# A change to a kernel

A Trainium2 kernel in raw Bass. Each change is traced through the code before it is run; then its result is given, and at the end why.

## The inputs

From the reference program:

~~~python
D_MODEL = 1024
BATCH = 1
SEQ = 512
DEPTH = 1
CTX_LEN = 256
GRID_W = 64
D_MIX = D_MODEL
HEAD_DIM = 64
ATT_HEADS = 8
ATT_KV_HEADS = 2
GQA_GROUP = ATT_HEADS // ATT_KV_HEADS
D_ATT = ATT_HEADS * HEAD_DIM
D_ATT_KV = ATT_KV_HEADS * HEAD_DIM
ATT_SCALE = HEAD_DIM ** -0.5
ROPE_THETA = 10000.0
ROPE_PAIRS = HEAD_DIM // 4
Q_BLOCK = 128
RWKV_HEADS = 8
RWKV_HEAD = 64
D_RWKV = RWKV_HEADS * RWKV_HEAD
D_DECAY_LORA = 64
D_AAA_LORA = 64
D_GATE_LORA = 128
D_RWKV_IN = 3 * D_RWKV + D_DECAY_LORA + D_AAA_LORA + D_GATE_LORA
D_IN = D_ATT + 2 * D_ATT_KV + D_RWKV_IN
ATT_CUTS = (D_ATT, D_ATT + D_ATT_KV, D_ATT + 2 * D_ATT_KV)
RWKV_CUTS = (D_RWKV, 2 * D_RWKV, 3 * D_RWKV, 3 * D_RWKV + D_DECAY_LORA,
             3 * D_RWKV + D_DECAY_LORA + D_AAA_LORA)
N_EXPERTS = 16
CAPACITY_FACTOR = 2
D_EXPERT = D_MODEL
N_MOD = 6
LN_EPS = 1e-5
RMS_EPS = 1e-6
GN_EPS = 64e-5
L2_EPS = 1e-12
ALPHA = (2.0 * DEPTH) ** 0.25
BETA = (8.0 * DEPTH) ** -0.25
DEPTH_2 = 2
N_HEADS_DIL = 6
def setup_inputs(seed=0):
    out = dict(first_inputs(seed))
    for name, value in second_inputs(seed + 1).items():
        if name != "x":
            out[name + "_2"] = value
    return out
def setup_inputs(seed=0):
    import zlib
    import numpy as np
    out = dict(_drawn_inputs(seed))
    spreads = {}
    factors = {'q_gain': 8.0,
     'k_gain': 8.0,
     'decay_up': 8.0,
     'lnx_g': 4.031,
     'lnx_b': 8.0,
     'diff_subln_gain_2': 4.851}
    for name, (base, spread) in spreads.items():
        noise = np.random.default_rng([zlib.crc32(name.encode()), seed]).standard_normal(out[name].shape)
        drawn = base * np.exp(spread * noise) if base else spread * noise
        out[name] = __import__('jax').numpy.asarray(drawn.astype(out[name].dtype))
    for name, factor in factors.items():
        out[name] = (out[name] * factor).astype(out[name].dtype)
    return out
~~~

## The kernel

This version passes the check below. Parts that the changes do not touch are left out, as marked.

~~~python
from contextlib import ExitStack
import math
import numpy as np
import concourse.bass as bass
from concourse import mybir
F32 = mybir.dt.float32
F32R = mybir.dt.float32r
ALU = mybir.AluOpType
ACT = mybir.ActivationFunctionType
AX = mybir.AxisListType
P = 128
D = 1024
KD = D // P
T, TC = 512, 256
NT, NTC = T // P, TC // P
NTA = NT + NTC
NALL = T + TC
HD = 64
NH, NKV = 8, 2
NE, CAP = 16, 64
NRW = 14
FF = 2816
NF = FF // P
# ... lines 24 to 27 left out
RING = 4
NEG = -1.0e30
def constants():
    t = np.arange(P)
    ident = np.eye(P, dtype=np.float32)
# ... lines 33 to 61 left out
    before = np.zeros((P, NT, T), np.float32)
    for i in range(NT):
        before[:, i] = (np.arange(T)[None, :] < (i * P + t)[:, None])
    slots = np.tile(np.arange(CAP, dtype=np.float32), (P, 1))
# ... lines 66 to 74 left out
    bias = np.concatenate([dil, dif])
    sufneg = -(s >= q).astype(np.float32)
    sb = np.stack([sufneg, -np.ones((P, P), np.float32), (s < q).astype(np.float32)], 1)
    rows = np.repeat(np.eye(NE, dtype=np.float32)[:, :, None], P, 2)
# ... lines 79 to 81 left out
class Marks:
    def __init__(self, known, final):
        self.known, self.now, self.final, self.sems = known, {}, final, {}
    def past(self, *key):
        lane, n = self.known.get(key, ("pe", 0))
        assert not self.final or key in self.known, key
        return self.sems[lane], n
class Lane:
    def __init__(self, name, engine, sem, marks):
        self.name, self.engine, self.sem, self.marks = name, engine, sem, marks
        self.wait_ge = engine.wait_ge
        self.n = 0
    def did(self, ins, *key):
        self.n += 1
        if key:
            self.marks.now[key] = (self.name, self.n)
    def name_last(self, *key):
        self.marks.now[key] = (self.name, self.n)
    def own(self):
        return self.sem, self.n
def build(nc, a, out, known, final, upto, debug):
    ctx = ExitStack()
    marks = Marks(known, final)
    with ctx:
        def sem(name):
            return ctx.enter_context(nc.semaphore(name))
        ARENA = 53208
# ... lines 109 to 121 left out
        banks = ctx.enter_context(nc.psum_tensor("banks", [P, 8, 512], F32))
# ... lines 123 to 136 left out
        class Stack:
            def __init__(self, at, end=ARENA):
                self.at, self.end = at, end
            def take(self, *shape):
                r = region(self.at, *shape)
                self.at += int(np.prod(shape))
                assert self.at <= self.end, ("arena", self.at, self.end)
                return r
# ... lines 145 to 153 left out
        ring_full = [sem(f"ring_full{i}") for i in range(RING)]
        small_in = [sem(f"small_in{i}") for i in range(40)]
        stored = sem("stored")
        past = marks.past
        V, S, TE, G = nc.vector, nc.scalar, nc.tensor, nc.gpsimd
        views = {"final_x": None}
        def program(l_):
            me = l_
            n_loads, smalls, stages = [0], {}, []
# ... lines 163 to 177 left out
            def stream(src, shape):
                n, v = stream_many([(shape, src)])
                return n, v[0]
# ... lines 181 to 184 left out
            def small(key, pairs, after=None):
                smalls[key] = (small_in[len(smalls)], 16 * len(pairs))
                if me.name == "sp":
                    if after:
                        for e in ("pe", "act", "dve", "pool"):
                            me.wait_ge(*past("end", after, e))
                    for dst, src in pairs:
                        me.engine.dma_start(dst, src).then_inc(smalls[key][0], 16)
            def stage(name, fence=True, **fns):
                if me.name == "sp":
                    stages.append(name)
                    return
                fn = fns.get(me.name)
                if fn is not None:
                    if stages and fence:
                        for other in ("pe", "act", "dve", "pool"):
                            me.wait_ge(*past("end", stages[-1], other))
                    fn(me)
                me.name_last("end", name, me.name)
                stages.append(name)
            def split(l, name, v, unit, depth):
                x_, lo, hi, n = unit
                if l is act:
# ... lines 208 to 211 left out
                    l.did(S.activation(hi, x_, ACT.Copy).then_inc(l.sem, 1), name, "hi", v)
# ... lines 213 to 220 left out
            def products(name, groups, act_extra=None, dve_extra=None, pool_fn=None, units=(), depth=2, fence=True, before=None):
# ... lines 222 to 225 left out
                def f_pe(l):
                    for i, g in enumerate(groups):
                        if i >= 8:
                            l.wait_ge(*past(name, "read", i - 8))
                        for n in g.get("loads", ()):
                            l.wait_ge(ring_full[n[0] % RING], n[1])
                        for k in g.get("have", ()):
                            l.wait_ge(*smalls[k])
# ... lines 234 to 239 left out
                        for j, m in enumerate(ms):
                            if m[0] == "t":
                                ins = TE.transpose(m[1](bank), m[2], m[3])
                            else:
                                ins = TE.matmul(m[1](bank), m[2], m[3], start=m[4], stop=m[5])
                        l.did(ins.then_inc(l.sem, 1), name, "made", i)
# ... lines 246 to 272 left out
            def copy_out(dst, view=lambda b: b):
                def read(l, bank):
                    if l is act:
                        l.did(S.activation(dst, view(bank), ACT.Copy).then_inc(l.sem, 1))
                    else:
                        l.did(V.tensor_copy(dst, view(bank)).then_inc(l.sem, 1))
                return read
            def acc(view, pairs):
                n = len(pairs)
                return [("m", view, x, y, i == 0, i == n - 1) for i, (x, y) in enumerate(pairs)]
            def halves(i):
                return "act" if i % 2 else "dve"
            ident = keep.take(P)
            ones = keep.take(P)
            mixT_at = keep.at
            mixT = keep.take(8, T)
            small("const", [(ident, a["k_ident"])])
            gt1 = keep.take(D)
            gt2 = keep.take(D)
            modcol = keep.take(48, 2)
            stats = keep.take(256)
            base = keep.branch()
            def norm_stage(name, src, dst, tiles, need, affine=None, into=None):
                st = stats[:, 0:tiles * 12].rearrange("p (a b c) -> p a b c", b=2, c=6)
                mv = stats[:, 80:80 + 2 * tiles].rearrange("p (a b) -> p a b", b=2)
                sd = stats[:, 100:100 + tiles]
                rs = stats[:, 110:110 + tiles]
                def f_dve(l):
                    for k in need:
                        l.wait_ge(*smalls[k])
# ... lines 303 to 309 left out
                    l.did(V.tensor_scalar(sd, mv[:, :, 1], LN_EPS, None, ALU.add).then_inc(l.sem, 1), name, "var")
# ... lines 311 to 313 left out
                    for i in range(tiles):
                        l.did(V.tensor_scalar(dst(i), src(i), mv[:, i, 0:1], rs[:, i:i + 1], ALU.subtract, ALU.mult).then_inc(l.sem, 1))
                    if affine:
                        g, b = affine
                        l.wait_ge(*l.own())
                        for i in range(tiles):
                            l.did(V.tensor_tensor(dst(i), dst(i), g, ALU.mult).then_inc(l.sem, 1), name, "gained", i)
                def f_act(l):
                    l.wait_ge(*past(name, "var"))
                    l.did(S.activation(rs, sd, ACT.Sqrt).then_inc(l.sem, 1), name, "sd")
                def f_pool(l):
                    if affine:
                        for i in range(tiles):
                            l.wait_ge(*past(name, "gained", i))
                            l.did(G.tensor_tensor(dst(i), dst(i), affine[1], ALU.add).then_inc(l.sem, 1))
# ... lines 329 to 380 stand in the diff
                    def read(l, bank, k=k):
                        v = bank[:, 0:n_tiles * P]
                        if col is None:
                            if l is act:
                                l.did(S.activation(dst_of(k), v, ACT.Copy).then_inc(l.sem, 1))
                            else:
                                l.did(V.tensor_copy(dst_of(k), v).then_inc(l.sem, 1))
                        else:
                            sc, sh = col(k)
                            if l is act:
                                l.did(S.activation(dst_of(k), v, ACT.Identity, bias=sh, scale=sc).then_inc(l.sem, 1))
                            else:
                                l.did(V.tensor_scalar(dst_of(k), v, sc, sh, ALU.mult, ALU.add).then_inc(l.sem, 1))
                    gs.append({"by": halves(k), "read": read, "mms": [
# ... lines 395 to 422 stand in the diff
                        l.did(G.memset(pb[:, i, c:c + 1], 0.0).then_inc(l.sem, 1))
            def cols_read(l, bank):
                l.did(V.tensor_copy(cols[:, 0:34], bank[:, 0:34]).then_inc(l.sem, 1))
                l.wait_ge(*l.own())
# ... lines 427 to 437 stand in the diff
            ctx_hi = in_r(m.at, KD, TC)
            m.take(KD, TC)
            hi_at = m.at
            m.take(2, 2048)
            h_lo = in_hT_r(w_in_hT, KD, NALL)
            h_hi_of = lambda k, t0, t1: (in_mix_r(mixT_at, KD, T)[:, k, t0:t1] if t1 <= T else ctx_hi[:, k, t0 - T:t1 - T])
            h_parts = lambda k, t0, t1: (h_hi_of(k, t0, t1), h_lo[:, k, t0:t1])
            def split_h(l):
                for i in range(4):
                    ks = slice(2 * i, 2 * i + 2)
                    for j, (t0, t1, hi) in enumerate(((0, T, in_mix_r(mixT_at, KD, T)), (T, NALL, ctx_hi))):
                        split(l, "w_in_h", 2 * i + j, (hT[:, ks, t0:t1], h_lo[:, ks, t0:t1], hi[:, ks, :], None), 2 * KD)
            groups, units = [], []
            def unit(c0, width):
                n = ws[c0 // 512][0]
                o, at_, u = c0 % 512, (n[0] % RING) * SLOT, len(units)
                hi = in_r(hi_at + (u % 2) * 2048, KD, width)
                lo = ring_r(at_, KD, 512)[:, :, o:o + width]
                units.append((region(at_, KD, 512)[:, :, o:o + width], lo, hi, n))
                return u, hi, lo, n
            for c0 in (0, 256, 512):
                u, hi, lo, n = unit(c0, 256)
                for t in range(NTA if c0 == 512 else NT):
                    dst = qkv[:, t, c0:c0 + 256] if t < NT else kvc[:, t - NT, :]
                    groups.append({"loads": [n], "unit": u, "by": "act", "read": copy_out(dst, lambda b: b[:, 0:256]),
                                   "mms": three(lambda b: b[:, 0:256], [
                                       (h_parts(k, t * P, (t + 1) * P), (hi[:, k, :], lo[:, k, :])) for k in range(KD)])})
            groups[0]["after"] = [("w_in_h", "lo", 7)]
            for j in range(NRW):
                u, hi, lo, n = unit(768 + j * P, P)
                for t0, t1, o in ((0, T, 1), (T, NALL, 3)):
                    def read(l, bank, j=j, t0=t0, t1=t1, o=o):
                        if j >= 2 and t0 == 0:
                            l.wait_ge(*past("shifted", j - 2))
                        l.did(S.activation(pb[:, j % 2, t0 + o:t1 + o], bank[:, 0:t1 - t0], ACT.Copy).then_inc(l.sem, 1),
                              "projected", j, t0)
                    groups.append({"loads": [n], "unit": u, "by": "act", "read": read,
                                   "mms": three(lambda b, n=t1 - t0: b[:, 0:n], [
                                       ((hi[:, k, :], lo[:, k, :]), h_parts(k, t0, t1)) for k in range(KD)])})
                groups[-1]["then"] = lambda l, j=j: shift(l, j)
            def shift(l, j):
                l.wait_ge(*past("projected", j, T))
                p, tt = pb[:, j % 2, :], tmp[:, j % 2, :]
                for t0, t1, o in ((0, T, 1), (T, NALL, 3)):
                    l.did(V.tensor_tensor(tt[:, t0:t1], p[:, t0 + o - 1:t1 + o - 1], p[:, t0 + o + 1:t1 + o + 1], ALU.add).then_inc(l.sem, 1))
                l.wait_ge(*l.own())
                l.did(V.tensor_scalar(tt, tt, hmu[:, j:j + 1], None, ALU.mult).then_inc(l.sem, 1))
                l.wait_ge(*l.own())
                for t0, t1, o in ((0, T, 1), (T, NALL, 3)):
                    l.did(V.scalar_tensor_tensor(out=sft[:, j, t0:t1], in0=p[:, t0 + o:t1 + o], scalar=omu[:, j:j + 1],
                                                 in1=tt[:, t0:t1], op0=ALU.mult, op1=ALU.add).then_inc(l.sem, 1), "shifted", j)
            products("w_in", groups, units=units, before=split_h)
            pass
            def attention(name, heads, width, score, val, dst, scale, bufs, bias=None, lam=None, need=()):
# ... lines 492 to 513 left out
                def f_pe(l):
                    for k in need:
                        l.wait_ge(*smalls[k])
                    def turn(u):
                        i, h, t = units[u]
                        l.wait_ge(*past(name, "P", u))
                        for g in range((n_key[t] + 3) // 4):
# ... lines 521 to 523 left out
                            for j in range(4 * g, min(4 * g + 4, n_key[t])):
                                ins = TE.transpose(banks[:, b, (j - 4 * g) * P:(j - 4 * g + 1) * P],
                                                   sb(u)[:, j * P:(j + 1) * P], ident)
                            l.did(ins.then_inc(l.sem, 1), name, "turned", u, g)
                    def values(u):
                        i, h, t = units[u]
                        if t == NT - 1:
# ... lines 531 to 535 left out
                            for j in range(n_key[t]):
                                q0 = 0 if full else j * P
                                ins = TE.matmul(banks[po:po + HD, 7, q0:T], val(h, j), pt[:, i % 2, j, q0:T],
                                                start=(j == 0), stop=(j == n_key[t] - 1))
                            l.did(ins.then_inc(l.sem, 1), name, "pv", i)
                    ahead = 4 if nset == 1 and not full else 2
                    for u in range(len(units) + lag + 1):
                        if u < len(units):
                            i, h, t = units[u]
                            if u >= ahead:
                                l.wait_ge(*past(name, "max" if bias is not None else "E", u - ahead))
                            for s, pieces in enumerate(score(h, t)):
                                w = width(t)
                                for q, k, c, n in pieces:
                                    ins = TE.matmul(sc_view(u, s, w)[:, c:c + n], q, k, start=True, stop=True)
                            l.did(ins.then_inc(l.sem, 1), name, "S", u)
# ... lines 552 to 555 left out
                def f_dve(l):
                    def finish(u):
# ... lines 558 to 564 left out
                        if nset == 2:
# ... lines 566 to 569 left out
                            l.did(V.scalar_tensor_tensor(out=p1, in0=p2, scalar=c[:, 5:6], in1=p1,
                                                         op0=ALU.mult, op1=ALU.add).then_inc(l.sem, 1), name, "P", u)
                        else:
                            l.did(V.tensor_scalar(p1, p1, c[:, 4:5], None, ALU.mult).then_inc(l.sem, 1), name, "P", u)
                    for u in range(len(units) + 1):
                        if u < len(units):
# ... lines 576 to 581 left out
                            for s in range(nset):
                                v = sc_view(u, s, w)
                                if bias is not None:
                                    x = sb(u)[:, 512 * s:512 * s + w]
                                    l.did(V.scalar_tensor_tensor(out=x, in0=v, scalar=scale, in1=bias(h, t),
                                                                 op0=ALU.mult, op1=ALU.add).then_inc(l.sem, 1))
                                    l.wait_ge(*l.own())
                                    v = x
                                l.did(V.reduce_max(c[:, s:s + 1], v, axis=AX.X).then_inc(l.sem, 1))
                            l.wait_ge(*l.own())
                            l.did(V.tensor_scalar(c[:, 0:nset], c[:, 0:nset], -1.0 if bias is not None else -scale,
# ... lines 593 to 595 left out
                def f_act(l):
                    def evac(u):
                        i, h, t = units[u]
                        for g in range((n_key[t] + 3) // 4):
# ... lines 600 to 603 left out
                            l.did(S.activation(pt[:, i % 2, 4 * g:4 * g + m_, t * P:(t + 1) * P],
                                               banks[:, tb_of[u, g][0], 0:m_ * P].rearrange("p (a b) -> p a b", b=P),
                                               ACT.Copy).then_inc(l.sem, 1), name, "T", u, g)
                    def out_(u):
                        i, h, t = units[u]
                        if t == NT - 1:
                            l.wait_ge(*past(name, "pv", i))
                            po = HD * (h % 2)
                            l.did(S.activation(dst(h), banks[po:po + HD, 7, :], ACT.Copy).then_inc(l.sem, 1), name, "out", i)
                    for u in range(len(units) + lag + 1):
                        if u < len(units):
# ... lines 615 to 618 left out
                            for s in range(nset):
                                src = sb(u)[:, 512 * s:512 * s + w] if bias is not None else sc_view(u, s, w)
                                l.did(S.activation(sb(u)[:, 512 * s:512 * s + w], src, ACT.Exp,
                                                   bias=c[:, s:s + 1], scale=1.0 if bias is not None else scale,
# ... lines 623 to 628 left out
                stage(name, pe=f_pe, act=f_act, dve=f_dve)
            def part_two():
                hole = Stack(base.at, base.at + KD * NALL)
                m2 = after_proj.branch()
                sb_at = m2.at
                gain = m2.take(640)
                rope = m2.take(NT, 64)
                kdup = m2.take(NTA, 2, 128)
                rms = m2.take(3, 44)
                qz = m2.take(NH, T)
                kT = m2.take(2, NALL)
                sbs = [region(sb_at + i * NALL, NALL) for i in range(3)]
                st = m2.take(3, 8)
                ptb = hole.branch().take(2, NTA, T)
                hh = hole.branch()
# ... lines 644 to 654 stand in the diff
                    for t in range(NTC):
                        l.did(V.tensor_tensor(sqc[:, t, :], kvc[:, t, 0:128], kvc[:, t, 0:128], ALU.mult).then_inc(l.sem, 1))
                    l.wait_ge(*l.own())
                    for t in range(NT):
                        l.did(V.reduce_sum(rms[:, 0, 10 * t:10 * t + 10], heads10(sq[:, t, :]), axis=AX.X).then_inc(l.sem, 1))
                    l.did(V.reduce_sum(rms[:, 0, 40:44], heads10(sqc.rearrange("p a b -> p (a b)")), axis=AX.X).then_inc(l.sem, 1))
                    l.wait_ge(*l.own())
                    l.did(V.tensor_scalar(rms[:, 1, :], rms[:, 0, :], 1.0 / HD, RMS_EPS, ALU.mult, ALU.add).then_inc(l.sem, 1), "qk_var")
                    l.wait_ge(*past("qk_sd"))
                    l.did(V.reciprocal(rms[:, 0, :], rms[:, 2, :]).then_inc(l.sem, 1))
                    l.wait_ge(*l.own())
                    for t in range(NT):
                        v = heads10(qkv[:, t, 0:640])
                        l.did(V.tensor_tensor(v, v, rms[:, 0, 10 * t:10 * t + 10].unsqueeze(2).to_broadcast([P, 10, HD]), ALU.mult).then_inc(l.sem, 1))
                    for t in range(NTC):
                        v = heads10(kvc[:, t, 0:128])
                        l.did(V.tensor_tensor(v, v, rms[:, 0, 40 + 2 * t:42 + 2 * t].unsqueeze(2).to_broadcast([P, 2, HD]), ALU.mult).then_inc(l.sem, 1))
# ... lines 672 to 674 left out
                    for t in range(NTC):
                        l.did(V.tensor_tensor(kvc[:, t, 0:128], kvc[:, t, 0:128], gain[:, 512:640], ALU.mult).then_inc(l.sem, 1))
                    l.wait_ge(*l.own())
                    for t in range(NT):
                        v = qkv[:, t, 0:640].rearrange("p (h x y e) -> p h x y e", h=10, x=2, y=2)
                        t1, t2 = v[:, :, :, 0, :], v[:, :, :, 1, :]
                        tab = rope[:, t, :].rearrange("p (y x e) -> p y x e", y=2, x=2)
                        cs = tab[:, 0].unsqueeze(1).to_broadcast([P, 10, 2, 16])
                        sn = tab[:, 1].unsqueeze(1).to_broadcast([P, 10, 2, 16])
                        l.did(V.tensor_tensor(r1, t1, cs, ALU.mult).then_inc(l.sem, 1))
                        l.did(V.tensor_tensor(r2, t2, sn, ALU.mult).then_inc(l.sem, 1))
                        l.did(V.tensor_tensor(r3, t2, cs, ALU.mult).then_inc(l.sem, 1))
                        l.did(V.tensor_tensor(r4, t1, sn, ALU.mult).then_inc(l.sem, 1))
                        l.wait_ge(*l.own())
                        l.did(V.tensor_tensor(t1, r1, r2, ALU.subtract).then_inc(l.sem, 1))
                        l.did(V.tensor_tensor(t2, r3, r4, ALU.add).then_inc(l.sem, 1))
                        l.wait_ge(*l.own())
                    for t in range(NTA):
                        src = qkv[:, t, 512:640] if t < NT else kvc[:, t - NT, 0:128]
                        for e in range(2):
                            l.did(V.tensor_copy(kdup[:, t, :, e * HD:(e + 1) * HD], heads10(src)).then_inc(l.sem, 1))
# ... lines 696 to 702 stand in the diff
                        for h in range(2):
                            hs = slice(64 * h, 64 * h + 64)
                            copy_out(qz[hs, 2 * k + h, :], lambda b, hs=hs: b[hs, :])(l, bank)
                    gs.append({"by": halves(k), "read": read, "mms": [
                        ("t", (lambda b, t=t: b[:, t * P:(t + 1) * P]), qkv[:, t, k * P:(k + 1) * P], ident)
                        for t in range(NT)]})
                def zero_q(l):
                    for h in range(NH):
                        z = 64 - 64 * (h % 2)
                        l.did(G.memset(qz[z:z + 64, h, :], 0.0).then_inc(l.sem, 1))
                gs += transpose_groups(lambda t: kdup[:, t].rearrange("p a b -> p (a b)"), lambda k: kT[:, k, 0:T], NT, 0, 2)
                gs += transpose_groups(lambda t: kdup[:, t].rearrange("p a b -> p (a b)"), lambda k: kT[:, k, T:NALL], NTC, NT, 2)
                products("qk_T", gs, pool_fn=zero_q)
                def score(h, t):
                    q = qz[:, h, t * P:(t + 1) * P]
# ... lines 718 to 723 left out
                attention("attend", list(range(NH)), lambda t: NALL, score, val,
# ... lines 725 to 727 left out
            def part_three():
                low = Stack(0, RING * SLOT)
                hole = Stack(base.at, base.at + KD * NALL)
                sft_at = base.at + KD * NALL + 64
                high = after_proj.branch()
                high.at -= NT * 768 + NTC * 256
# ... lines 734 to 744 left out
                vtm = hole.take(NTA, 4, 192)
# ... lines 746 to 749 left out
                kkn = high.take(4, NALL)
                RA = high.take(CELLS, 256)
                XT = high.take(CELLS, 2, 256)
# ... lines 753 to 755 left out
                vdead = Stack(sft_at + V_ * NALL, sft_at + 12 * NALL)
# ... lines 757 to 761 left out
                W_ = region(cells_from, 2, 4, 192)
# ... lines 763 to 794 left out
                def gates_pool(l):
                    l.did(G.memset(upd[64:128], 0.0).then_inc(l.sem, 1))
                    l.did(G.memset(upi[0:64], 0.0).then_inc(l.sem, 1))
# ... lines 798 to 801 left out
                        def read(l, bank, j=j, t0=t0, t1=t1):
                            l.did(V.tensor_scalar(sq[:, j, t0:t1], bank[:, 0:t1 - t0], L2_EPS ** 2, None, ALU.max).then_inc(l.sem, 1),
                                  "kk_squares")
# ... lines 805 to 830 left out
                def step(n):
# ... lines 832 to 835 left out
                        def read(l, bank, d=d):
                            l.did(V.tensor_tensor(sw[:, d, :], bank, w0[:, d, :], ALU.add).then_inc(l.sem, 1), nm, "w", d)
# ... lines 838 to 902 left out
                            def read(l, bank, q=q, h=h, d=d):
                                l.did(V.tensor_tensor(Gm[:, q, h, :], bank, masks[:, d, :], ALU.mult).then_inc(l.sem, 1), nm, "Gm", q, h)
# ... lines 905 to 942 left out
                    def lev_pe(l):
                        def second(i, q):
# ... lines 945 to 949 left out
                            for h in range(2):
                                p1 = P1(q)[:, h * P:(h + 1) * P]
                                tt = XT[:, q, h, P:256]
                                ins = TE.matmul(b[:, h * 256:h * 256 + P], tt, p1, start=True, stop=True)
                                if i < 6:
                                    ins = TE.matmul(b[:, h * 256 + P:h * 256 + 256], p1, tt, start=True, stop=True)
                            l.did(ins.then_inc(l.sem, 1), lv, "XTmade", i, q)
                        for i in range(1, 7):
                            for q in range(CELLS):
# ... lines 959 to 967 left out
                                for h in range(2):
                                    ins = TE.matmul(b[:, h * P:(h + 1) * P], Al(q)[:, h * P:(h + 1) * P], XT[:, q, h, 0:P],
# ... lines 970 to 998 left out
                    def seq_pe(l):
                        for d in range(2):
# ... lines 1001 to 1003 left out
                            for q in range(4 * d, 4 * d + 4):
                                if n:
                                    TE.matmul(banks[:, d, js(q)], RA[:, q, 0:P], state[:, d, q % 4, :], start=True, stop=False)
                                for h in range(2):
                                    ins = TE.matmul(banks[:, d, js(q)], Gm[:, q, h, 256:384], window(v, q, h),
# ... lines 1009 to 1011 left out
                        for d in range(2):
                            l.wait_ge(*past(sq_, "zeros", d))
                            l.wait_ge(*past(sq_, "W", d))
                            for q in range(4 * d, 4 * d + 4):
                                for h in range(2):
                                    ins = TE.matmul(banks[:, 2 + d, js(q)], XT[:, q, h, 0:P], window(W_[:, d], q, h),
                                                    start=(h == 0), stop=(h == 1))
                            l.did(ins.then_inc(l.sem, 1), sq_, "Umade", d)
                        for d in range(2):
                            l.wait_ge(*past(sq_, "U", d))
                            c = order[d][n]
                            if n < NTA - 1:
                                for q in range(4 * d, 4 * d + 4):
                                    TE.matmul(banks[:, 4 + d, js(q)], BKt[:, q, 0, :], both(U_[:, d])[:, q % 4], start=True, stop=False)
                                    ins = TE.matmul(banks[:, 4 + d, js(q)], BKt[:, q, 1, :], both(vtm[:, c])[:, q % 4],
                                                    start=False, stop=True)
                                l.did(ins.then_inc(l.sem, 1), sq_, "Smade", d)
                            if c < NT:
                                for q in range(4 * d, 4 * d + 4):
                                    TE.matmul(banks[:, 6 + d, js(q)], RA[:, q, P:256], state[:, d, q % 4, :], start=True, stop=False)
                                    for h in range(2):
                                        TE.matmul(banks[:, 6 + d, js(q)], Gm[:, q, h, 128:256], window(U_[:, d], q, h),
                                                  start=False, stop=False)
                                        ins = TE.matmul(banks[:, 6 + d, js(q)], Gm[:, q, h, 384:512], window(vtm[:, c], q, h),
# ... lines 1036 to 1094 left out
                small("lnx", [(lg, a["lnx_g"].to_broadcast([P, 512])), (lb, a["lnx_b"].to_broadcast([P, 512]))],
                      after="rwkv5seq")
# ... lines 1097 to 1134 left out
            def part_four():
# ... lines 1136 to 1140 left out
                small("ln1", [(xr, a["x"][0].rearrange("(t p) n -> p t n", p=P)),
                              (g1, a["ln1_g"].to_broadcast([P, D])), (b1, a["ln1_b"].to_broadcast([P, D]))],
                      after="rwkv5seq")
# ... lines 1144 to 1148 left out
                            def read(l, bank, hf=hf, t=t, i=i):
                                if hv:
                                    l.wait_ge(*smalls[hv])
                                v = slice(hf * 512, hf * 512 + 512)
                                l.wait_ge(*l.own())
                                l.did(V.tensor_tensor(tmpx[:, i % 2, :], bank, gate[:, v], ALU.mult).then_inc(l.sem, 1))
                                l.wait_ge(*l.own())
                                l.did(V.scalar_tensor_tensor(out=x_new[:, t, v], in0=x_old[:, t, v], scalar=ALPHA,
                                                             in1=tmpx[:, i % 2, :], op0=ALU.mult, op1=ALU.add).then_inc(l.sem, 1))
# ... lines 1158 to 1178 left out
                slots = sm.take(CAP)
# ... lines 1180 to 1205 left out
                def spread(l):
                    l.wait_ge(*smalls["rows"])
                    for e in range(NE):
                        if e >= 8:
                            l.wait_ge(*past("affb", e - 8))
                        l.did(TE.matmul(banks[:, e % 8, :], rows16[:, e, :], affT[0:NE, :], start=True, stop=True)
                              .then_inc(l.sem, 1), "spread", e)
# ... lines 1213 to 1270 left out
                        def read(l, bank, k=k, v=v):
                            sc, sh = modcol[:, 32 + k, 0:1], modcol[:, 24 + k, 0:1]
                            if l is act:
                                l.did(S.activation(xinT[:, k, v], bank, ACT.Identity, bias=sh, scale=sc).then_inc(l.sem, 1))
                            else:
                                l.did(V.tensor_scalar(xinT[:, k, v], bank, sc, sh, ALU.mult, ALU.add).then_inc(l.sem, 1))
# ... lines 1277 to 1309 left out
                                def read(l, bank, q=q, hf=hf, v=v):
                                    l.wait_ge(*past(ex_, "sig", q, hf))
                                    if q >= 2:
                                        l.wait_ge(*past(ex_, "turned", q - 2))
                                    l.did(V.tensor_tensor(hid[:, q % 2, v], bank, sgt[:, hf, :], ALU.mult).then_inc(l.sem, 1), ex_, "gated", 2 * q + hf)
                                g["first"] = ("act", first)
                            else:
                                def read(l, bank, q=q, hf=hf, v=v):
                                    l.wait_ge(*l.own())
                                    l.did(V.tensor_tensor(hid[:, q % 2, v], bank, hid[:, q % 2, v], ALU.mult).then_inc(l.sem, 1), ex_, "hid", q, hf)
# ... lines 1320 to 1326 left out
                        def read(l, bank, q=q, hf=hf):
                            if q >= 2:
                                l.wait_ge(*past(ex_, "downed", q - 2))
                            l.did(S.activation(hidT[:, q % 2, 4 * hf:4 * hf + 4, :], bank.rearrange("p (a b) -> p a b", b=P),
                                               ACT.Copy).then_inc(l.sem, 1), ex_, "hidT", q, hf)
# ... lines 1332 to 1358 left out
            def part_five():
                x = region(base.at, NT, D)
                hT_at = base.at + 4 * D
                hT = region(hT_at, KD, T)
# ... lines 1363 to 1374 left out
                small("second", [(grows[0:96, :], gains.rearrange("l n (k p) -> (l n k) p", p=P)),
# ... lines 1376 to 1378 left out
                      after="norm_x2")
# ... lines 1380 to 1420 left out
                def between(name, coef, key, last=False):
# ... lines 1422 to 1448 left out
                    def f_dve(l):
                        def add(t):
# ... lines 1451 to 1480 left out
                    def f_pe(l):
                        if last:
                            return
                        for t in range(NT):
                            l.wait_ge(*past(name, "xs", t))
                            for hf in range(2):
                                for i in range(4):
                                    k = 4 * hf + i
                                    ins = TE.transpose(banks[:, 2 * t + hf, i * P:(i + 1) * P], xs[:, t, k * P:(k + 1) * P], ident)
                                l.did(ins.then_inc(l.sem, 1), name, "turned", t, hf)
                    stage(name, act=f_act, dve=f_dve, pe=f_pe)
                def ffn(l_, f_):
# ... lines 1493 to 1518 left out
                            def read(l, bank, f=f):
                                l.wait_ge(*past(nm, "sig", f))
                                l.did(V.tensor_tensor(hid[:, f, :], bank, hid[:, f, :], ALU.mult).then_inc(l.sem, 1))
# ... lines 1522 to 1549 left out
                    def down_pe(l):
                        for u in range(pairs):
                            l.wait_ge(*past(dn, "lo", u))
                            _, w_lo, w_hi, n = w_units[u]
                            for c in range(2):
                                f = 2 * u + c
                                for t in range(NT):
                                    ts = slice(t * P, (t + 1) * P)
                                    for hf in range(2):
# ... lines 1559 to 1563 left out
                                        ins = TE.matmul(bank, h_lo, w_hi[:, c, ns], start=False, stop=(f == NF - 1))
# ... lines 1565 to 1606 left out
                            def read(l, bank, i=i):
                                if 10 <= i < 13:
                                    if l is act:
                                        l.did(S.activation(qk[:, i, :], bank, ACT.Copy, scale=HD ** -0.5).then_inc(l.sem, 1))
                                    else:
                                        l.did(V.tensor_scalar(qk[:, i, :], bank, HD ** -0.5, None, ALU.mult).then_inc(l.sem, 1))
                                elif i < 3:
                                    for h in range(2):
                                        hs = slice(64 * h, 64 * h + 64)
                                        copy_out(qz_a(2 * i + h)[hs, :], lambda b, hs=hs: b[hs, :])(l, bank)
                                else:
                                    copy_out(qk[:, i, :])(l, bank)
# ... lines 1619 to 1751 left out
                                l.did(S.activation(sp[:, i % 2, :], sp[:, i % 2, :], ACT.Ln, bias=1.0).then_inc(l.sem, 1), nb, "ln", i)
# ... lines 1753 to 1845 left out
            if me.name == "sp":
# ... lines 1847 to 1851 left out
                for name in debug or ():
                    v = views[name]
                    shape = [v.shape[i] for i in range(len(v.shape))]
                    sends.append((nc.dram_tensor("dbg_" + name, shape, F32, kind="ExternalOutput").ap(), v))
# ... lines 1856 to 1899 left out
~~~

## The check

Each version is built for the chip and then run in the instruction-level simulator with its race detector on. The run must end, and the outputs must be finite and agree with the reference within bounds. A version can fail by a data race, a semaphore race, a deadlock, NaN or inf, wrong values, a read of memory that it has not written, or a refusal by the build. The simulator fills memory that was never written with NaN and refuses most reads of bytes that still belong to an earlier tile.

## Change 1, to the kernel above

~~~diff
--- before.py
+++ after.py
@@ -329,52 +329,120 @@
                 stage(name, dve=f_dve, act=f_act, pool=f_pool)
             m = base.branch()
             hT = m.take(KD, NALL)
+            cols = m.take(64)
+            xc = m.take(NTA, D)
+            xn = m.take(NTA, D)
+            c16, sg16, rows48 = m.take(P), m.take(16), m.take(P)
+            front_mod = (m.take(KD, 32), m.take(4, 512))
+            sil, bcol, sel = stats[:, 128:144], stats[:, 144:192], stats[:, 192:224]
             m = base.branch()
-            c16, sil, sg16 = m.take(P), m.take(16), m.take(16)
-            modrow, brow = m.take(6 * D), m.take(6 * D)
+            m.at += KD * NALL + 64 + NRW * NALL + NT * 768 + NTC * 256 + 2 * 772 + 2 * NALL
+            omu, hmu = m.take(NRW), m.take(NRW)
+            rows = m.take(P)
+            vec = lambda ap: ap.rearrange("(k p) -> k p", p=P)
+            brows = a["b_ada"].rearrange("o (k p) -> (o k) p", p=P)
             small("mod", [(c16[0:8, :], a["c"].rearrange("o (k p) -> (o k) p", p=P)),
                           (c16[8:16, :], a["c_ctx"].rearrange("(k p) -> k p", p=P)),
-                          (brow[0:1, :], a["b_ada"]), (brow[1:2, :], a["b_ada"])])
-            xc = m.take(NTA, D)
-            xn = m.take(NTA, D)
+                          (rows48[0:48, :], brows)])
             small("x", [(xc[:, 0:NT, :], a["x"][0].rearrange("(t p) n -> p t n", p=P)),
                         (xc[:, NT:NTA, :], a["ctx"][0].rearrange("(t p) n -> p t n", p=P))])
+            w_ada = a["w_ada"][0].rearrange("(k p) n -> p k n", p=P)
+            stream_mod = lambda n: stream(w_ada[:, :, n * 512:(n + 1) * 512], (KD, 512))
+            first_mods = [stream_mod(n) for n in range(4)]
+            small("cols", [(rows[0:14, :], vec(a["tshift_mu"][0])), (rows[14:18, :], vec(a["k_k"][0])),
+                           (rows[18:22, :], vec(a["k_a"][0])),
+                           (rows[22:26, :], a["r_k"][0].rearrange("(k h) n -> k (h n)", h=2)),
+                           (rows[26:34, :], a["iclr_a0"][0].rearrange("d (k p) -> (d k) p", p=P))])
+            def pad_silu(l, pad):
+                l.did(V.tensor_copy(pad[:, :, 0:2], sil.rearrange("p (v k) -> p k v", k=KD)).then_inc(l.sem, 1))
             def silu_c_read(l, bank):
                 l.did(S.activation(sg16, bank[:, 0:16], ACT.Sigmoid).then_inc(l.sem, 1), "silu_c")
             def silu_c(l):
+                l.did(V.reduce_sum(sel, ident.rearrange("p (a b) -> p b a", b=32), axis=AX.X).then_inc(l.sem, 1))
                 l.wait_ge(*past("silu_c"))
                 l.did(V.tensor_tensor(sil, banks[:, 0, 0:16], sg16, ALU.mult).then_inc(l.sem, 1))
+                l.wait_ge(*past("pads_clear"))
+                l.wait_ge(*l.own())
+                pad_silu(l, front_mod[0])
+            def bcol_read(l, bank):
+                l.did(V.tensor_copy(bcol, bank[:, 0:48]).then_inc(l.sem, 1))
+                l.wait_ge(*l.own())
+                for j in (8, 32):
+                    l.did(V.tensor_scalar(bcol[:, j:j + 8], bcol[:, j:j + 8], 1.0, None, ALU.add).then_inc(l.sem, 1))
             def fill_ones(l):
+                l.did(G.memset(front_mod[0], 0.0).then_inc(l.sem, 1), "pads_clear")
                 l.did(G.memset(ones, 1.0).then_inc(l.sem, 1))
             products("c_T", [{"have": ("mod", "const"), "by": "act", "read": silu_c_read,
-                              "mms": [("t", lambda b: b[:, 0:16], c16[0:16, :], ident[0:16, 0:16])]}],
+                              "mms": [("t", lambda b: b[:, 0:16], c16[0:16, :], ident[0:16, 0:16])]},
+                             {"by": "dve", "read": bcol_read,
+                              "mms": [("t", lambda b: b[:, 0:48], rows48[0:48, :], ident[0:48, 0:48])]}],
                      dve_extra=silu_c, pool_fn=fill_ones)
-            silv = sil.rearrange("p (v k) -> p k v", k=KD)
-            w_ada = a["w_ada"][0].rearrange("(k p) n -> p k n", p=P)
-            groups = []
-            for n in range(12):
-                ln, w = stream(w_ada[:, :, n * 512:(n + 1) * 512], (KD, 512))
-                cs = slice(n * 512, (n + 1) * 512)
-                def read(l, bank, cs=cs):
-                    l.did(V.tensor_tensor(modrow[0:2, cs], bank[0:2, :], brow[0:2, cs], ALU.add).then_inc(l.sem, 1))
-                groups.append({"loads": [ln], "by": "dve", "read": read,
-                               "mms": acc(lambda b: b[0:2, :], [(silv[:, k, :], w[:, k, :]) for k in range(KD)])})
+            class Mods:
+                def __init__(self, name, slots, pad, part, wide=None, brow=None):
+                    self.name, self.slots, self.pad, self.part = name, slots, pad, part
+                    self.wide, self.brow = wide, brow
+                def pe(self, l):
+                    for i in range(len(self.slots) + 1):
+                        if i < len(self.slots):
+                            self.rows(l, i)
+                        if i >= 1:
+                            self.spread(l, i - 1)
+                def rows(self, l, i):
+                    n, (ld, w) = self.slots[i]
+                    l.wait_ge(ring_full[ld[0] % RING], ld[1])
+                    if i >= 4:
+                        l.wait_ge(*past(self.name, "part", i - 4))
+                    for k in range(KD):
+                        q = 32 * (k % 4)
+                        ins = TE.matmul(banks[q:q + 32, i % 4, :], self.pad[:, k, :], w[:, k, :], start=(k < 4), stop=(k >= 4),
+                                        tile_position=(0, q))
+                    l.did(ins.then_inc(l.sem, 1), self.name, "rows", i)
+                    l.name_last("freed", ld[0])
+                def spread(self, l, i):
+                    n, (ld, w) = self.slots[i]
+                    l.wait_ge(*past(self.name, "part", i))
+                    if i >= 4:
+                        l.wait_ge(*past(self.name, "out", i - 4))
+                    part = self.part[:, i % 4, :]
+                    if n // 2 in (2, 5):
+                        for j in range(4):
+                            TE.matmul(banks[:, 4 + i % 4, j * P:(j + 1) * P],
+                                      ident[0:48, 4 * n + j:4 * n + j + 1].to_broadcast([48, P]), self.brow[0:48, :],
+                                      start=(j == 0), stop=False, skip_group_check=True)
+                        ins = TE.matmul(banks[:, 4 + i % 4, :], self.wide, part, start=False, stop=True, skip_group_check=True)
+                    else:
+                        for j in range(4):
+                            ins = TE.matmul(banks[:, 4 + i % 4, 2 * j:2 * j + 2], part[:, j * P:(j + 1) * P], sel[:, 0:2],
+                                            start=True, stop=True)
+                    l.did(ins.then_inc(l.sem, 1), self.name, "spread", i)
+                def act(self, l):
+                    for i in range(len(self.slots) + 1):
+                        if i < len(self.slots):
+                            l.wait_ge(*past(self.name, "rows", i))
+                            if i >= 4:
+                                l.wait_ge(*past(self.name, "spread", i - 4))
+                            l.did(S.activation(self.part[:, i % 4, :], banks[:, i % 4, :], ACT.Copy).then_inc(l.sem, 1),
+                                  self.name, "part", i)
+                        if i >= 1:
+                            self.settle(l, i - 1)
+                def settle(self, l, i):
+                    n = self.slots[i][0]
+                    l.wait_ge(*past(self.name, "spread", i))
+                    bank = banks[:, 4 + i % 4, :]
+                    if n // 2 in (2, 5):
+                        dst = (gt1 if n // 2 == 2 else gt2)[:, n % 2 * 512:n % 2 * 512 + 512]
+                        l.did(S.activation(dst, bank, ACT.Copy).then_inc(l.sem, 1), self.name, "out", i)
+                    else:
+                        for j in range(4):
+                            l.did(S.activation(modcol[:, 4 * n + j, :], bank[:, 2 * j:2 * j + 2], ACT.Identity,
+                                               bias=bcol[:, 4 * n + j:4 * n + j + 1]).then_inc(l.sem, 1), self.name, "out", i)
             norm_stage("norm1", lambda i: xc[:, i, :], lambda i: xn[:, i, :], NTA, ["x"])
-            groups[0]["after"] = [("end", "c_T", "dve")]
-            products("mod_rows", groups, fence=False)
-            def modcol_read(l, bank):
-                l.did(V.tensor_copy(modcol, bank[:, 0:96].rearrange("p (a b) -> p a b", b=2)).then_inc(l.sem, 1))
-                l.wait_ge(*l.own())
-                for j in (8, 32):
-                    l.did(V.tensor_scalar(modcol[:, j:j + 8, :], modcol[:, j:j + 8, :], 1.0, None, ALU.add).then_inc(l.sem, 1))
-            groups = [{"by": "dve", "read": modcol_read,
-                       "mms": [("t", (lambda b, j=j: b[:, 2 * j:2 * j + 2]), modrow[0:2, j * P:(j + 1) * P],
-                                ident[0:2, 0:2]) for j in range(48)]}]
-            for dst, j in ((gt1, 2), (gt2, 5)):
-                for hf in range(2):
-                    groups.append({"by": "act", "read": copy_out(dst[:, hf * 512:(hf + 1) * 512]),
-                                   "mms": acc(lambda b: b, [(ones[0:1, :], modrow[0:1, j * D + hf * 512:j * D + hf * 512 + 512])])})
-            products("mod_cols", groups)
+            mods = Mods("mods1", list(enumerate(first_mods)), *front_mod)
+            def mods_pe(l):
+                for e in ("dve", "pool"):
+                    l.wait_ge(*past("end", "c_T", e))
+                mods.pe(l)
+            stage("mods1", fence=False, pe=mods_pe, act=mods.act)
             def transpose_groups(src, dst_of, n_tiles, tile0, nk, col=None, width=P):
                 gs = []
                 for k in range(nk):
@@ -395,28 +463,18 @@
                         ("t", (lambda b, i=i: b[:, i * P:(i + 1) * P]), src(tile0 + i)[:, k * P:(k + 1) * P], ident)
                         for i in range(n_tiles)]})
                 return gs
-            products("h_T",
-                     transpose_groups(lambda i: xn[:, i, :], lambda k: hT[:, k, 0:T], NT, 0, KD,
-                                      lambda k: (modcol[:, 8 + k, 0:1], modcol[:, k, 0:1])) +
-                     transpose_groups(lambda i: xn[:, i, :], lambda k: hT[:, k, T:NALL], NTC, NT, KD,
-                                      lambda k: (modcol[:, 8 + k, 1:2], modcol[:, k, 1:2])))
             m = base.branch()
             w_in_hT = m.at
             hT = m.take(KD, NALL)
-            cols = m.take(64)
+            m.take(64)
             sft = m.take(NRW, NALL)
             qkv = m.take(NT, 768)
             kvc = m.take(NTC, 256)
             after_proj = m.branch()
             pb = m.take(2, 772)
             tmp = m.take(2, NALL)
-            omu, hmu = m.take(NRW), m.take(NRW)
-            rows = m.take(P)
-            vec = lambda ap: ap.rearrange("(k p) -> k p", p=P)
-            small("cols", [(rows[0:14, :], vec(a["tshift_mu"][0])), (rows[14:18, :], vec(a["k_k"][0])),
-                           (rows[18:22, :], vec(a["k_a"][0])),
-                           (rows[22:26, :], a["r_k"][0].rearrange("(k h) n -> k (h n)", h=2)),
-                           (rows[26:34, :], a["iclr_a0"][0].rearrange("d (k p) -> (d k) p", p=P))], after="h_T")
+            m.take(2 * NRW)
+            m.take(P)
             def pad_zero(l):
                 for i in range(2):
                     for c in (0, 513, 514, 771):
@@ -427,11 +485,16 @@
                 l.did(V.tensor_scalar(omu, cols[:, 0:NRW], -1.0, 1.0, ALU.mult, ALU.add).then_inc(l.sem, 1))
                 l.did(V.tensor_scalar(hmu, cols[:, 0:NRW], 0.5, None, ALU.mult).then_inc(l.sem, 1))
                 l.wait_ge(*l.own())
-            products("cols", [{"have": ("cols",), "by": "dve", "read": cols_read,
-                               "mms": [("t", lambda b: b[:, 0:34], rows[0:34, :], ident[0:34, 0:34])]}],
-                     pool_fn=pad_zero)
+            products("h_T",
+                     transpose_groups(lambda i: xn[:, i, :], lambda k: hT[:, k, 0:T], NT, 0, KD,
+                                      lambda k: (modcol[:, 8 + k, 0:1], modcol[:, k, 0:1])) +
+                     transpose_groups(lambda i: xn[:, i, :], lambda k: hT[:, k, T:NALL], NTC, NT, KD,
+                                      lambda k: (modcol[:, 8 + k, 1:2], modcol[:, k, 1:2])) +
+                     [{"have": ("cols",), "by": "dve", "read": cols_read,
+                       "mms": [("t", lambda b: b[:, 0:34], rows[0:34, :], ident[0:34, 0:34])]}], pool_fn=pad_zero)
             w_in = a["w_in"][0].rearrange("(k p) n -> p k n", p=P)
             ws = [stream(w_in[:, :, s * 512:(s + 1) * 512], (KD, 512)) for s in range(5)]
+            later_mods = [(n, stream_mod(n)) for n in range(4, 12)]
             in_mix_r, in_hT_r = parts_of("mix_r", mixT_at, KD * T), parts_of("in_hT_r", w_in_hT, KD * NALL)
             m.at += -m.at % 8
             in_r = parts_of("in_r", m.at, KD * TC + 4096)
@@ -644,11 +707,19 @@
                 sq = hh.take(NT, 640)
                 sqc = hh.take(NTC, 128)
                 r1, r2, r3, r4 = (hh.take(10, 2, 16) for _ in range(4))
+                part2 = hh.take(4, 512)
+                assert hh.at <= hole.end
+                pad2, wide2, brow2 = m2.take(KD, 32), m2.take(P), m2.take(P)
                 gs = [(gain[:, h * HD:(h + 1) * HD], a["q_gain"].to_broadcast([P, HD])) for h in range(NH)]
                 gs += [(gain[:, h * HD:(h + 1) * HD], a["k_gain"].to_broadcast([P, HD])) for h in range(NH, NH + NKV)]
                 small("qk", gs + [(rope, a["k_rope"])], after="w_in")
+                small("mod2", [(brow2[0:48, :], brows)])
                 heads10 = lambda ap: ap.rearrange("p (h n) -> p h n", n=HD)
+                mods = Mods("mods2", later_mods, pad2, part2, wide2, brow2)
                 def qk_dve(l):
+                    l.wait_ge(*past("pad2_clear"))
+                    pad_silu(l, pad2)
+                    l.name_last("pad2")
                     l.wait_ge(*smalls["qk"])
                     for t in range(NT):
                         l.did(V.tensor_tensor(sq[:, t, :], qkv[:, t, 0:640], qkv[:, t, 0:640], ALU.mult).then_inc(l.sem, 1))
@@ -696,7 +767,16 @@
                 def qk_act(l):
                     l.wait_ge(*past("qk_var"))
                     l.did(S.activation(rms[:, 2, :], rms[:, 1, :], ACT.Sqrt).then_inc(l.sem, 1), "qk_sd")
-                stage("qk_norm", dve=qk_dve, act=qk_act)
+                    mods.act(l)
+                def qk_pe(l):
+                    l.wait_ge(*smalls["mod2"])
+                    l.wait_ge(*past("pad2"))
+                    l.wait_ge(*past("wide2"))
+                    mods.pe(l)
+                def qk_pool(l):
+                    l.did(G.memset(pad2, 0.0).then_inc(l.sem, 1), "pad2_clear")
+                    l.did(G.tensor_copy(wide2, sel[:, 0:1].to_broadcast([P, P])).then_inc(l.sem, 1), "wide2")
+                stage("qk_norm", pe=qk_pe, dve=qk_dve, act=qk_act, pool=qk_pool)
                 gs = []
                 for k in range(4):
                     def read(l, bank, k=k):
~~~

### Trace

1. The diff, in order.
 - Buffers: `cols`, `xc`, `xn`, `c16`, `sg16`, `rows48` and `front_mod` (pad [P,8,32], part [P,4,512]). `sil`, `bcol`, `sel` move into `stats` 128:224. `omu`, `hmu`, `rows` are placed at base+23624.
 - Loads: `mod` now loads `rows48`. Four `first_mods` streams follow; `cols` moves up and loses its `after`.
 - `c_T` gains the `bcol` group. `silu_c` builds `sel` and fills the pad.
 - Class `Mods` uses banks 0-3 for rows and 4-7 for spread. Stage `mods1` replaces `mod_rows` and `mod_cols`.
 - `h_T` absorbs the `cols` group and `pad_zero`.
 - Eight `later_mods` streams are added after the five `ws` streams.
 - `part_two` adds `part2`, `pad2`, `wide2`, `brow2`, small `mod2`, and PE, ACT and Pool work inside `qk_norm`.

2. Front layout in floats from base: hT 0-6144, cols to 6208, xc to 12352, xn to 18496, c16 to 18624, sg16 to 18640, rows48 to 18768, pad to 19024, part to 21072. `pb` starts at 6144+64+10752+3072+512 = 20544, inside part slot 2 (20048-20560). Does `pad_zero` write float 20544 while `Mods` still uses it? `pad_zero` is the `pool_fn` of `h_T`, a fenced stage whose predecessor is `mods1`, and the fence waits for the PE and ACT ends of `mods1`. That closes the overlap. `rows` at 23652 lies past every early buffer, so `cols` needs no `after` for it.

3. `stats`: norm1 with six tiles uses 0:72, 80:92, 100:106 and 110:116. `sil` 128:144, `bcol` 144:192 and `sel` 192:224 are disjoint and within 256.

4. `silu_c` begins with `V.reduce_sum(sel, ident...)`, with no wait of its own. Who orders `ident`? The group 1 read on DVE waits for a PE transpose, and PE waits on `const` before group 0. That holds if `dve_extra` follows the reads. The order is in left-out lines; the separate `before=` hook suggests the extra comes afterwards. This stays a small doubt.

5. Pad: Pool clears it and marks `pads_clear`; DVE waits for that and for its own `sil`, then writes columns 0:2. `mods_pe` waits for the DVE and Pool ends of `c_T`, covering pad, `sel` and `bcol`. ACT reads `bcol` only after PE's later signals.

6. `rows`, i=0: k=0..3 start in quadrants 0, 32, 64, 96; k=4..7 accumulate there. The Trainium skill's PSUM page gives the cleared region as bank × written quadrants, so four groups open in one bank do not clear each other. Each output covers 32 partitions, matching `tile_position=(0, q)`.

7. `sel[p,b]` is 1 where p mod 32 = b. So `part.T @ sel[:,0:2]` sums the four partial products for c and c_ctx. For n=3, j=3 it writes `modcol` 15. The values 8:16 and 32:40 of `bcol` get +1, as the old code did. For gates, n=4: row 16+j of `brow2` is broadcast over columns of j; only j=0 starts. The other columns find cleared bits and overwrite, then the `wide2` product adds over all 512. n=4,5 fill `gt1`; n=10,11 fill `gt2`. The numbers are right.

8. Bank reuse: rows i=4 waits for `part` 0, spread i=4 waits for `out` 0, and ACT's part i=4 waits for spread 0. For i=7 the same waits name 3. No PSUM bank is shared unordered.

9. `part2`: `hh` holds 2560+256+1280+2048 = 6144 floats, exactly KD*NALL, so the assertion holds. The old hT bytes are dead after `w_in`, and the stage fence orders PE, ACT, DVE and Pool. `wide2` and `pad2` have named waits in `qk_pe`.

10. `brow2` lies over old projection scratch, yet `small("mod2", ...)` has no `after`. Can its DMA overwrite live bytes? On SP it follows `small("qk", ..., after="w_in")`, whose waits already hold SP until `w_in` ends. That closes the race, and makes `mod2` depend on SP's program order.

11. That SP order is: loads 0-3 (first mods), `cols`, loads 4-8 (`ws`), loads 9-16 (later mods), then `qk`, then `mod2`. RING is 4. Load 4 reuses slot 0 after `freed` 0 from mods1. Loads 9-12 reuse slots 1, 2, 3, 0 after loads 5-8, which `w_in` consumes. Nothing stops there.

12. Load 13 goes to slot 13 % 4 = 1, held by load 9. Who frees load 9? Only `l.name_last("freed", ld[0])` in `Mods.rows` for mods2 i=0. That runs inside `mods.pe(l)`, called from `qk_pe`.

13. `qk_pe` begins `l.wait_ge(*smalls["mod2"])`, before any row product. The `mod2` increment comes from a DMA that SP issues only after load 16 in its program. If stream loads are issued in place on SP, as `small` is through `me.engine.dma_start`, SP stands at load 13 waiting for `freed` 9; PE stands at `mod2` before producing `freed` 9. Eight loads need four slots released by the very stage that waits for the later DMA. No other lane can release them.

14. Could issue placement break the ring? The body of `stream_many` (left-out lines 163 to 177) holds the issuing queue. The printed parts have one load lane, `sp`, inline smalls, and a `freed` key per load; a slot cannot be refilled before its reader without such a wait. Also, `qk_dve` fills `pad2` before waiting on `qk`, which fits `qk` arriving late behind the streams. The old code had no such cycle: its twelve mod loads were consumed by `mod_rows`, which needed only smalls issued earlier.

15. DVE in `qk_norm` waits on `qk`, also behind load 13, so ACT's wait for `qk_var` stalls as well. The whole stage stops, on every schedule.

16. Weighing: layout, quadrant sums, banks and bias rows close. The `sel` read rests on an unseen order. The foremost fault is the cycle SP load 13 → `freed` 9 → `qk_pe` → `mod2` → SP. The forecast is a deadlock in `qk_norm`, with the uncertainty lying in the unprinted stream body.

Verdict before the run: it deadlocks (chance of passing: 24 in 100).

### Result

The version deadlocked.

~~~text
DeadlockException: Deadlock detected!
simulate(): machine quiescent with 28 timeline(s) still parked — deadlock:
  core 0 I-19125: parked on SemWait { wait: SyncWait { sync_type: semaphore, id: 102, ant_name: Some("dve_results"), wait_mode: sem_ge_imm, wait_value: Some(151), wait_reg: None }, receive_overhead_ns: 8 }
  core 0 I-1913: parked on SemWait { wait: SyncWait { sync_type: semaphore, id: 114, ant_name: Some("small_in5"), wait_mode: sem_ge_imm, wait_value: Some(16), wait_reg: None }, receive_overhead_ns: 12 }
  core 0 I-22991: parked on SemWait { wait: SyncWait { sync_type: semaphore, id: 113, ant_name: Some("small_in4"), wait_mode: sem_ge_imm, wait_value: Some(176), wait_reg: None }, receive_overhead_ns: 7 }
[cut]
~~~

## Trying a fix

Steps 12 and 13 found this cycle: `small_in5` at 16 is the `mod2` wait of `qk_pe`, and `small_in4` at 176 is the eleven `qk` DMAs that step 15 names. SP's own wait is cut. Loads 13 to 16 must be issued behind `mod2`.

~~~diff
--- before.py
+++ after.py
@@ -495,5 +495,5 @@
             w_in = a["w_in"][0].rearrange("(k p) n -> p k n", p=P)
             ws = [stream(w_in[:, :, s * 512:(s + 1) * 512], (KD, 512)) for s in range(5)]
-            later_mods = [(n, stream_mod(n)) for n in range(4, 12)]
+            later_mods = [(n, stream_mod(n)) for n in range(4, 8)]
             in_mix_r, in_hT_r = parts_of("mix_r", mixT_at, KD * T), parts_of("in_hT_r", w_in_hT, KD * NALL)
             m.at += -m.at % 8
@@ -715,6 +715,7 @@
                 small("qk", gs + [(rope, a["k_rope"])], after="w_in")
                 small("mod2", [(brow2[0:48, :], brows)])
+                last_mods = [(n, stream_mod(n)) for n in range(8, 12)]
                 heads10 = lambda ap: ap.rearrange("p (h n) -> p h n", n=HD)
-                mods = Mods("mods2", later_mods, pad2, part2, wide2, brow2)
+                mods = Mods("mods2", later_mods + last_mods, pad2, part2, wide2, brow2)
                 def qk_dve(l):
                     l.wait_ge(*past("pad2_clear"))
~~~

Loads 9 to 12 need only slots that `w_in` frees, so SP reaches `qk` and `mod2`; PE then marks `freed` 9 to 12 and loads 13 to 16 follow. Numbers and slots stay the same if no left-out line streams between `w_in` and `part_two`. The arena grows by nothing. The main risk is a race or a wrong gate value in `mods2`, which has never run; its waits and sums recount correctly. Chance of passing: 86 in 100.

The patched version passed the check.

The run confirms that the cycle is gone and that the values hold; the patched version was not run on a chip. The patch cures the fault and gives up nothing: in the failing version too, load 13 could not start before `freed` 9. The forecast's condition that nothing else streams between `w_in` and `part_two` was a guess at left-out lines. The three edits were tested together.

## Why change 1 failed

The rule that decides the case is that a ring slot's refill waits for its reader, and that an in-order queue holds everything behind that wait. It comes from the code's `freed` key and the message; the wait itself is in unprinted lines.

Before the change, `mod_rows` consumed all twelve mod loads and waited for no small queued behind them. A chip would hang too, since the semaphore waits are in the program; not run.

The trace in hindsight. The forecast was right, by the real cause. Steps 11 to 13 decided it, and they hold. Step 13 rested on `stream_many` being issued in place on SP, and step 14 admitted that its body is left out; the message and the reordering in the patched version bear it out. The doubt in step 4, that `sel` reads `ident` in time, rested on unseen order; the patched version keeps those lines, and no race was reported in it. Step 14's remark that the late wait on `qk` "fits `qk` arriving late" was a guess and decided nothing.

To carry over. When loads are prefetched on an in-order issuing queue through a ring, count them against the slots: if one must wait for a slot that a later stage frees, check that every transfer that must land before that slot is freed, through waits on any engine, is issued before that load.
